# Differential attention: order of work-bank uses within a step, and order of ScalarE's softmax, projection and evacuation work

A Trainium2 kernel in raw Bass, reviewed for correctness before it was run.

## The reference

~~~python
import math
import jax, jax.numpy as jnp
from jax import lax
import numpy as np
D_MODEL = 1024
BATCH = 1
SEQ = 128
DEPTH = 2
DEC_BATCH = 1
DEC_SEQ = 1024
PAST_LEN = 128
GRID_W = 64
N_MIXERS = 2
N_DIFF_LAYERS = (DEPTH + 1) // 2
N_GQA_LAYERS = DEPTH // 2
DIFF_HEADS = 8
DIFF_HEAD_DIM = 64
DIFF_WIDTH = DIFF_HEADS * 2 * DIFF_HEAD_DIM
GQA_HEADS = 16
GQA_KV_HEADS = 4
GQA_GROUP = GQA_HEADS // GQA_KV_HEADS
GQA_HEAD_DIM = 64
GQA_Q_WIDTH = GQA_HEADS * GQA_HEAD_DIM
GQA_KV_WIDTH = GQA_KV_HEADS * GQA_HEAD_DIM
ROPE_DIM = 64
ROPE_THETA = 10000.0
D_FF = 2816
CONV_WIDTH = 3
Q_BLOCK = 128
NORM_EPS = 1e-6
N_MOD = 6
kernel_name = "hybrid_diffattn_gqa_convffn_dit_step"
def rms_norm(x, w):
    xf = x.astype(jnp.float32)
    y = xf * lax.rsqrt(jnp.mean(xf * xf, axis=-1, keepdims=True) + NORM_EPS)
    return (y * w.astype(jnp.float32)).astype(x.dtype)
def axial_rope_tables(n_tokens, dtype):
    n_rows = n_tokens // GRID_W
    row, col = jnp.meshgrid(jnp.arange(n_rows, dtype=jnp.float32),
                            jnp.arange(GRID_W, dtype=jnp.float32), indexing="ij")
    row, col = row.reshape(-1), col.reshape(-1)
    axis_dim = ROPE_DIM // 2
    inv_freq = ROPE_THETA ** (-jnp.arange(0, axis_dim, 2, dtype=jnp.float32) / axis_dim)
    ang_r = row[:, None] * inv_freq
    ang_c = col[:, None] * inv_freq
    ang = jnp.concatenate([ang_r, ang_r, ang_c, ang_c], axis=-1)
    return jnp.cos(ang).astype(dtype), jnp.sin(ang).astype(dtype)
def rotate_half_axial(x):
    a = ROPE_DIM // 2
    h = a // 2
    xr, xc = x[..., :a], x[..., a:]
    rh = lambda u: jnp.concatenate([-u[..., h:], u[..., :h]], axis=-1)
    return jnp.concatenate([rh(xr), rh(xc)], axis=-1)
def apply_rope(x, cos, sin):
    return x * cos + rotate_half_axial(x) * sin
def sweep_query_blocks(block_fn, q):
    *lead, s, d = q.shape
    nb = s // Q_BLOCK
    qb = jnp.moveaxis(q.reshape(*lead, nb, Q_BLOCK, d), -3, 0)
    out = lax.map(block_fn, qb)
    out = jnp.moveaxis(out, 0, -3)
    return out.reshape(*out.shape[:-3], s, out.shape[-1])
def diff_qkv(h, w_qkv, rope):
    b, s, _ = h.shape
    q, k, v = jnp.split(h @ w_qkv, 3, axis=-1)
    heads = lambda t: t.reshape(b, s, DIFF_HEADS, 2 * DIFF_HEAD_DIM).transpose(0, 2, 1, 3)
    q, k, v = heads(q), heads(k), heads(v)
    if rope is not None:
        cos, sin = rope
        def rot(t):
            t5 = t.reshape(b, DIFF_HEADS, s, 2, DIFF_HEAD_DIM)
            return apply_rope(t5, cos[:, None], sin[:, None]).reshape(t.shape)
        q, k = rot(q), rot(k)
    return q, k, v
def diff_attend(q, k, v, lam_params, lam_init, subln_w):
    lp = lam_params.astype(jnp.float32)
    lam = jnp.exp(jnp.sum(lp[0] * lp[1])) - jnp.exp(jnp.sum(lp[2] * lp[3])) + lam_init
    k1, k2 = k[..., :DIFF_HEAD_DIM], k[..., DIFF_HEAD_DIM:]
    scale = DIFF_HEAD_DIM ** -0.5
    def block(qb):
        q1, q2 = qb[..., :DIFF_HEAD_DIM], qb[..., DIFF_HEAD_DIM:]
        p1 = jax.nn.softmax(jnp.einsum("bhqd,bhkd->bhqk", q1, k1).astype(jnp.float32) * scale, axis=-1)
        p2 = jax.nn.softmax(jnp.einsum("bhqd,bhkd->bhqk", q2, k2).astype(jnp.float32) * scale, axis=-1)
        a = (p1 - lam * p2).astype(v.dtype)
        return jnp.einsum("bhqk,bhkd->bhqd", a, v)
    o = sweep_query_blocks(block, q)
    o = rms_norm(o, subln_w) * (1.0 - lam_init)
    b, nh, s, dv = o.shape
    return o.transpose(0, 2, 1, 3).reshape(b, s, nh * dv)
def gqa_qkv(h, w_qkv, q_norm_w, k_norm_w, rope):
    b, s, _ = h.shape
    qkv = h @ w_qkv
    q = qkv[..., :GQA_Q_WIDTH].reshape(b, s, GQA_KV_HEADS, GQA_GROUP, GQA_HEAD_DIM).transpose(0, 2, 3, 1, 4)
    k = qkv[..., GQA_Q_WIDTH:GQA_Q_WIDTH + GQA_KV_WIDTH].reshape(b, s, GQA_KV_HEADS, GQA_HEAD_DIM).transpose(0, 2, 1, 3)
    v = qkv[..., GQA_Q_WIDTH + GQA_KV_WIDTH:].reshape(b, s, GQA_KV_HEADS, GQA_HEAD_DIM).transpose(0, 2, 1, 3)
    q, k = rms_norm(q, q_norm_w), rms_norm(k, k_norm_w)
    if rope is not None:
        cos, sin = rope
        q, k = apply_rope(q, cos, sin), apply_rope(k, cos, sin)
    return q, k, v
def gqa_attend(q, k, v):
    scale = GQA_HEAD_DIM ** -0.5
    def block(qb):
        p = jax.nn.softmax(jnp.einsum("bhgqd,bhkd->bhgqk", qb, k).astype(jnp.float32) * scale, axis=-1)
        return jnp.einsum("bhgqk,bhkd->bhgqd", p.astype(v.dtype), v)
    o = sweep_query_blocks(block, q)
    b, hk, g, s, d = o.shape
    return o.transpose(0, 3, 1, 2, 4).reshape(b, s, hk * g * d)
def conv_ffn(h, w_up, conv_w, conv_b, w_down):
    u = h @ w_up
    s = u.shape[1]
    up = jnp.pad(u, ((0, 0), (1, 1), (0, 0)))
    u = up[:, :s] * conv_w[0] + up[:, 1:s + 1] * conv_w[1] + up[:, 2:s + 2] * conv_w[2] + conv_b
    g, val = jnp.split(u, 2, axis=-1)
    return (jax.nn.silu(g) * val) @ w_down
def adaln_params(cond, mod_w, mod_b):
    m = jax.nn.silu(cond) @ mod_w + mod_b
    return jnp.split(m[:, None, :], N_MOD, axis=-1)
def modulate(x, norm_w, shift, scale):
    return rms_norm(x, norm_w) * (1.0 + scale) + shift
def lambda_init(layer_idx):
    return 0.8 - 0.6 * math.exp(-0.3 * layer_idx)
def setup_inputs(seed: int = 0) -> dict:
    key = jax.random.key(seed)
    ks = jax.random.split(key, 25)
    nrm = lambda k, shape: jax.random.normal(k, shape, jnp.float32)
    dh2 = 2 * DIFF_HEAD_DIM
    return {
        "x_prompt": nrm(ks[0], (BATCH, SEQ, D_MODEL)),
        "x_sample": nrm(ks[1], (DEC_BATCH, DEC_SEQ, D_MODEL)),
        "cache_k_diff": nrm(ks[2], (DEC_BATCH, N_DIFF_LAYERS, DIFF_HEADS, PAST_LEN, dh2)),
        "cache_v_diff": nrm(ks[3], (DEC_BATCH, N_DIFF_LAYERS, DIFF_HEADS, PAST_LEN, dh2)),
        "cache_k_gqa": nrm(ks[4], (DEC_BATCH, N_GQA_LAYERS, GQA_KV_HEADS, PAST_LEN, GQA_HEAD_DIM)),
        "cache_v_gqa": nrm(ks[5], (DEC_BATCH, N_GQA_LAYERS, GQA_KV_HEADS, PAST_LEN, GQA_HEAD_DIM)),
        "c": nrm(ks[6], (DEC_BATCH, D_MODEL)),
        "c_ctx": nrm(ks[7], (D_MODEL,)),
        "mod_w": nrm(ks[8], (DEPTH, D_MODEL, N_MOD * D_MODEL)) * D_MODEL ** -0.5,
        "mod_b": nrm(ks[9], (DEPTH, N_MOD * D_MODEL)) * 0.02,
        "norm_attn": 1.0 + 0.05 * nrm(ks[10], (DEPTH, D_MODEL)),
        "norm_ffn": 1.0 + 0.05 * nrm(ks[11], (DEPTH, D_MODEL)),
        "w_qkv_diff": nrm(ks[12], (N_DIFF_LAYERS, D_MODEL, 3 * DIFF_WIDTH)) * D_MODEL ** -0.5,
        "w_o_diff": nrm(ks[13], (N_DIFF_LAYERS, DIFF_WIDTH, D_MODEL)) * DIFF_WIDTH ** -0.5,
        "lambda_diff": 0.1 * nrm(ks[14], (N_DIFF_LAYERS, 4, DIFF_HEAD_DIM)),
        "subln_diff": 1.0 + 0.05 * nrm(ks[15], (N_DIFF_LAYERS, dh2)),
        "w_qkv_gqa": nrm(ks[16], (N_GQA_LAYERS, D_MODEL, GQA_Q_WIDTH + 2 * GQA_KV_WIDTH)) * D_MODEL ** -0.5,
        "w_o_gqa": nrm(ks[17], (N_GQA_LAYERS, GQA_Q_WIDTH, D_MODEL)) * GQA_Q_WIDTH ** -0.5,
        "q_norm_gqa": 1.0 + 0.05 * nrm(ks[18], (N_GQA_LAYERS, GQA_HEAD_DIM)),
        "k_norm_gqa": 1.0 + 0.05 * nrm(ks[19], (N_GQA_LAYERS, GQA_HEAD_DIM)),
        "w_up": nrm(ks[20], (DEPTH, D_MODEL, 2 * D_FF)) * D_MODEL ** -0.5,
        "conv_w": nrm(ks[21], (DEPTH, CONV_WIDTH, 2 * D_FF)) * CONV_WIDTH ** -0.5,
        "conv_b": nrm(ks[22], (DEPTH, 2 * D_FF)) * 0.02,
        "w_down": nrm(ks[23], (DEPTH, D_FF, D_MODEL)) * D_FF ** -0.5,
        "final_norm": 1.0 + 0.05 * nrm(ks[24], (D_MODEL,)),
    }
def reference(x_prompt, x_sample, cache_k_diff, cache_v_diff, cache_k_gqa, cache_v_gqa, c, c_ctx,
              mod_w, mod_b, norm_attn, norm_ffn, w_qkv_diff, w_o_diff, lambda_diff, subln_diff,
              w_qkv_gqa, w_o_gqa, q_norm_gqa, k_norm_gqa, w_up, conv_w, conv_b, w_down, final_norm):
    def token_mixer(h, l, rope, ctx_kv):
        j = l // N_MIXERS
        if l % N_MIXERS == 0:
            q, k, v = diff_qkv(h, w_qkv_diff[j], rope)
            kk, vv = (k, v) if ctx_kv is None else (jnp.concatenate([ctx_kv[0], k], axis=2),
                                                     jnp.concatenate([ctx_kv[1], v], axis=2))
            o = diff_attend(q, kk, vv, lambda_diff[j], lambda_init(l), subln_diff[j])
            return o @ w_o_diff[j], k, v
        q, k, v = gqa_qkv(h, w_qkv_gqa[j], q_norm_gqa[j], k_norm_gqa[j], rope)
        kk, vv = (k, v) if ctx_kv is None else (jnp.concatenate([ctx_kv[0], k], axis=2),
                                                 jnp.concatenate([ctx_kv[1], v], axis=2))
        o = gqa_attend(q, kk, vv)
        return o @ w_o_gqa[j], k, v
    def layer(x, cond, l, rope, ctx_kv):
        sh_a, sc_a, g_a, sh_f, sc_f, g_f = adaln_params(cond, mod_w[l], mod_b[l])
        o, k, v = token_mixer(modulate(x, norm_attn[l], sh_a, sc_a), l, rope, ctx_kv)
        x = x + g_a * o
        f = conv_ffn(modulate(x, norm_ffn[l], sh_f, sc_f), w_up[l], conv_w[l], conv_b[l], w_down[l])
        return x + g_f * f, k, v
    xp = x_prompt
    kd, vd, kg, vg = [], [], [], []
    for l in range(DEPTH):
        xp, k, v = layer(xp, c_ctx[None, :], l, None, None)
        if l % N_MIXERS == 0:
            kd.append(k); vd.append(v)
        else:
            kg.append(k); vg.append(v)
    y_prompt = rms_norm(xp, final_norm)
    new_k_diff = jnp.stack(kd, axis=1)
    new_v_diff = jnp.stack(vd, axis=1)
    new_k_gqa = jnp.stack(kg, axis=1)
    new_v_gqa = jnp.stack(vg, axis=1)
    xs = x_sample
    rope = axial_rope_tables(xs.shape[1], xs.dtype)
    for l in range(DEPTH):
        j = l // N_MIXERS
        if l % N_MIXERS == 0:
            ctx_kv = (cache_k_diff[:, j], cache_v_diff[:, j])
        else:
            ctx_kv = (cache_k_gqa[:, j], cache_v_gqa[:, j])
        xs, _, _ = layer(xs, c, l, rope, ctx_kv)
    y_sample = rms_norm(xs, final_norm)
    return (y_prompt, y_sample, new_k_diff, new_v_diff, new_k_gqa, new_v_gqa)
_drawn_inputs = setup_inputs
def setup_inputs(seed=0):
    import zlib
    import numpy as np
    out = dict(_drawn_inputs(seed))
    spreads = {}
    factors = {'cache_k_gqa': 5.487, 'cache_v_gqa': 5.064, 'q_norm_gqa': 8.0, 'conv_b': 3.801}
    for name, (base, spread) in spreads.items():
        noise = np.random.default_rng([zlib.crc32(name.encode()), seed]).standard_normal(out[name].shape)
        drawn = base * np.exp(spread * noise) if base else spread * noise
        out[name] = __import__('jax').numpy.asarray(drawn.astype(out[name].dtype))
    for name, factor in factors.items():
        out[name] = (out[name] * factor).astype(out[name].dtype)
    return out
~~~

## The kernel before

This version passed the check below.

Parts that the change does not touch are left out, as marked.

~~~python
from collections import namedtuple
from contextlib import ExitStack
import numpy as np
import concourse.bass as bass
from concourse import mybir
F32 = mybir.dt.float32
F32R = mybir.dt.float32r
ALU = mybir.AluOpType
ACT = mybir.ActivationFunctionType
AX = mybir.AxisListType
P = 128
D = 1024
KC = D // P
NS = 1024
NP = 128
T = NS + NP
TT = T // P
NB = 384
NN = T // NB
PAST = 128
EPS = 1e-6
GRID_W = 64
HEADS = 8
DH = 64
SCALE = DH ** -0.5
KW = PAST + NS + NP
QT = NS // P
NKEY = PAST + NS
D_FF = 2816
FC = D_FF // P
GROUPS = FC // 2
PADT = NS + 1 + NP
WORK = 6
LAMBDA_INIT = 0.2
SH_A, SC_A, G_A, SH_F, SC_F, G_F = (KC * i for i in range(6))
NMOD = 6 * KC
# ... lines 37 to 45 left out
class Ring:
    def __init__(self, before, per_head, names, head):
        self.names = {n: i for i, n in enumerate(names)}
        assert len(self.names) == len(names)
        self.before, self.per_head, self.head = before, per_head, head
        self.index = 0 if head is None else head
# ... lines 52 to 83 left out
def build(nc, a):
# ... lines 85 to 87 left out
    with ctx:
        sb = lambda n, s, d=F32: ctx.enter_context(nc.sbuf_tensor(n, s, d))
        g.PS = ctx.enter_context(nc.psum_tensor("psum", [P, 8, 512], F32))
# ... lines 91 to 101 left out
        g.x_save = nc.dram_tensor("x_save", [P, KC, T], F32, kind="Internal").ap()
# ... lines 103 to 106 left out
        g.oh_save = nc.dram_tensor("oh_save", [HEADS, P, T], F32, kind="Internal").ap()
        g.ol_save = nc.dram_tensor("ol_save", [HEADS, P, T], F32, kind="Internal").ap()
        g.k_save = nc.dram_tensor("k_save", [2, P, 2, KW], F32, kind="Internal").ap()
        g.v_save = nc.dram_tensor("v_save", [2, P, (KW // P) * P], F32, kind="Internal").ap()
        with ExitStack() as s:
            g.x = s.enter_context(nc.sbuf_tensor("x_a", [P, KC, T], F32))
            phase_input(g)
            phase_norm(g, 0)
        for layer in range(2):
            with ExitStack() as s:
                (phase_diff_attention, phase_gqa_attention)[layer](g)
            with ExitStack() as s:
                g.x = s.enter_context(nc.sbuf_tensor(f"x_{layer}", [P, KC, T], F32))
# ... lines 120 to 122 left out
PC_C, PC_CTX, PC_NA, PC_NF, PC_FIN, PC_SUB, PC_QN, PC_KN = 0, 8, 16, 32, 48, 56, 57, 58
PC_MB = P
PC_CW = 2 * P
PC_CB = PC_CW + 2 * 3 * 2 * FC
def scope(g, name, sbufs, sems, shared=None, reused=False):
    s = ExitStack()
    held = {n: s.enter_context(g.nc.sbuf_tensor(f"{name}_{n}", shape, dt)) for n, (shape, dt) in sbufs.items()}
    for n in sems.split():
        if reused:
            held[n] = g.nc.alloc_semaphore(name=f"{name}_{n}")
        elif shared is None:
            held[n] = s.enter_context(g.nc.semaphore(f"{name}_{n}"))
        else:
            if n not in shared:
                shared[n] = g.stack.enter_context(g.nc.semaphore(n))
# ... lines 138 to 142 left out
def phase_input(g):
# ... lines 144 to 152 left out
    with stack, nc.Block() as block:
        @block.sync
        def _(sp):
            sp.wait_ge(b.zeroed, 1)
            R = b.rows
# ... lines 158 to 376 left out
OUT_DMAS = (1, 4)
# ... lines 378 to 395 left out
OUT_LOADS = 16 * 2 * (HEADS - 1)
# ... lines 397 to 400 left out
def store_output(g, pool, b, h, p, last, y, start):
    t0, n = PAIRS[p]
    pieces = 2 * (len(PAIRS) * h + p)
    cols = slice(t0 * P, (t0 + n) * P)
    y = y[:, 0:n * P]
# ... lines 406 to 423 left out
WO_ORDER = [(m, n) for m in range(KC - 2) for n in range(NN)] + [(m, n) for n in range(NN) for m in (KC - 2, KC - 1)]
DN_ORDER = [(m, n) for n in range(NN) for m in range(KC)]
WO_END = {m: max(i for i, (mm, _) in enumerate(WO_ORDER) if mm == m) + 1 for m in range(KC)}
# ... lines 427 to 510 left out
def phase_trunk(g, layer):
# ... lines 512 to 521 left out
    DN = KC * NN
# ... lines 523 to 905 left out
SWAP = 16 * 8
STACK = 16 * 4
# ... lines 908 to 920 left out
        link(dve.tensor_tensor(x[:, s], x[:, s], cos[:, :], ALU.mult))
    elif step == 1:
        link(dve.tensor_tensor(rot, rot, sin[:, :], ALU.mult))
    elif step == 2:
        link(dve.tensor_tensor(x[:, s], x[:, s], rot, ALU.add))
    elif step == 3:
        link(dve.tensor_copy(hi_part[:, 0:width], x[:, 0:width]))
    else:
        link(dve.tensor_tensor(lo_part[:, 0:width], x[:, 0:width], hi_part[:, 0:width].bitcast(F32), ALU.subtract))
def rotate_and_split(link, dve, x, lo_part, hi_part, off, width, cos, sin, rot=None):
    for step in range(ROPE_STEPS):
        rotate_step(step, link, dve, x, lo_part, hi_part, off, width, cos, sin, rot)
ROPE_STEPS = 5
def scores(g, pe, b, m, t):
    spans = [(n, n * NB, NB) for n in range(NN)] if t < QT else [(0, NKEY, P)]
    for n, key, width in spans:
        for q in (b.qsh, b.qsl):
            last = pe.matmul(g.PS[:, 3 * m + n, 0:width], q[:, m, t * P:(t + 1) * P], b.ks[:, m, key:key + width],
                             start=q is b.qsh, stop=q is b.qsl)
    return last
def banks(g, m, t):
    return g.PS[:, 3 * m:3 * m + 3, 0:NB] if t < QT else g.PS[:, 3 * m, 0:P]
def like_banks(row, t):
    return row.rearrange("p (n t) -> p n t", n=NN) if t < QT else row[:, 0:P]
def keys(t):
    return NKEY if t < QT else P
TILES = QT + 1
STEPS = TILES + 1
def groups_of(t):
    return [(0, 3), (3, 3), (6, 3)] if t < QT else [(0, 1)]
PAIRS = [(0, 2), (2, 2), (4, 2), (6, 2), (8, 1)]
def transposes(g, pe, bank, row, c0, n):
    for c in range(n):
        last = pe.transpose(g.PS[:, bank, c * P:(c + 1) * P], row[:, (c0 + c) * P:(c0 + c + 1) * P], g.ident[:, :])
    return last
def value_chunk(t0, c):
    return c if t0 < QT else KW // P - 1
def phase_diff_attention(g):
    nc, a, PS = g.nc, g.a, g.PS
    w = chunks(a.w_qkv_diff[0])
    b, stack = scope(g, "da", {
        "cos": ([P, NS], F32), "sin": ([P, NS], F32),
        "q": ([P, T], F32), "k": ([P, KW], F32), "vt": ([P, T], F32),
        "nqh": ([P, 2, T], F32R), "nql": ([P, 2, T], F32R), "nkh": ([P, 2, KW], F32R), "nkl": ([P, 2, KW], F32R),
        "rk": ([P, NS], F32), "rq": ([P, NS], F32),
        "v": ([P, KW // P, P], F32), "e0": ([P, 2, NKEY], F32), "e1": ([P, NKEY], F32),
        "pt": ([P, TT, 2 * P], F32), "o": ([P, 2, 2 * P], F32), "sq": ([P, 2, 2 * P], F32), "y": ([P, 2, 2 * P], F32),
        "yh": ([P, 2 * P], F32R), "yl": ([P, 2 * P], F32R), "ck": ([P, P], F32), "ko": ([P, P], F32),
        "nb": ([P, 2], F32), "l": ([P, 2], F32), "rl": ([P, 1], F32), "c2": ([P, 1], F32), "el": ([P, TT], F32),
        "ms": ([P, 5, 2], F32), "r": ([P, 5, 2], F32), "wsub": ([P, 1], F32)},
        "tab w_in0 w_in1 w_hi w_lo free0 free1 full s_mm nmax exp prob rope kswap qswap"
        " ck_in cv_in ko_out v_out r_d y_out sub soft y_split wo_in0 wo_in1 wo_hi wo_lo o_in", reused=True)
    free = {WORK: b.free0, WORK + 1: b.free1}
    w_in = [b.w_in0, b.w_in1]
    PROJ = [("k", 0), ("k", 1), ("k", 2), ("q", 0), ("q", 1), ("q", 2), ("v", 0), ("v", 1), ("v", 2)]
    PV_AT, ST_AT, BC_AT = {2: [0], 4: [1], 6: [2], 8: [3], 9: [4]}, {3: [0], 5: [1], 7: [2], 9: [3, 4]}, {4: [0], 6: [1], 8: [2], 9: [3, 4]}
    K_ROPE, Q_ROPE = {4: (0, 1), 5: (2, 3), 6: (4,)}, {7: (0, 1, 2), 8: (3, 4)}
    W_HI_AT = {1: "q", 4: "v", 7: "k"}
    Y0 = 3
    def step_uses(s, ahead):
        u = [("vt", i) for i in range(3)] if s == 0 else [("T", s - 1, i) for i in range(len(groups_of(s - 1)))]
        if ahead and s < len(PROJ):
            u += [("W",) + PROJ[s]]
        u += [("PV", p) for p in PV_AT.get(s, [])]
        u += [("ST", p) for p in ST_AT.get(s, [])]
        if ahead and s in (2, 3):
            u += [("ck",) if s == 2 else ("ko",)]
        u += [("BC", p) for p in BC_AT.get(s, [])]
        return u
    FIRST = [("W", "k", 0), ("W", "k", 1), ("W", "k", 2), ("ck",), ("ko",), ("W", "q", 0), ("W", "q", 1), ("W", "q", 2),
             ("W", "v", 0), ("W", "v", 1), ("W", "v", 2)]
    BODY = [u for s in range(STEPS) for u in step_uses(s, True)]
    LAST = [u for s in range(STEPS) for u in step_uses(s, False)]
    assert len(BODY) % 2 == 0
    AFTER_PV = len(BODY) - BODY.index(("PV", 4)) - 1
    DONE_BEFORE_LAST = len(FIRST) + (HEADS - 1) * len(BODY)
    UNIT = {"k": 0, "q": 1, "v": 2}
    COL = {"q": 0, "k": HEADS, "v": 2 * HEADS}
    Head = namedtuple("Head", "index pair odd")
    def heads(eng, first, body):
        first(Ring(0, 0, FIRST, None))
        with eng.Fori(0, HEADS // 2 - 1) as i:
            for odd in range(2):
                body(Head(2 * i + odd, i, odd), Ring(len(FIRST) + odd * len(BODY), 2 * len(BODY), BODY, i), True, True)
        pair = HEADS // 2 - 1
        body(Head(HEADS - 2, pair, 0), Ring(len(FIRST) + (HEADS - 2) * len(BODY), 0, BODY, 0), True, False)
        body(Head(HEADS - 1, pair, 1), Ring(len(FIRST) + (HEADS - 1) * len(BODY), 0, LAST, 0), False, False)
    def after(h, n):
        return Head(h.index + n, h.pair + (h.odd + n) // 2, (h.odd + n) % 2)
    HEAD0 = Head(0, 0, 0)
    def slot(h, x):
        return (3 * h.odd + UNIT[x]) % 2
    def loaded(h, x):
        return 16 * (3 * h.pair + (3 * h.odd + UNIT[x]) // 2 + 1)
    def unit(h, x):
        return 3 * h.index + UNIT[x]
    with stack, nc.Block() as block:
        @block.sync
        def _(sp):
            def load_w(h, x, fresh=False):
                if not fresh:
                    sp.wait_ge(b.w_lo, unit(h, x) - 1)
                sp.dma_start(g.wr[:, slot(h, x), :, :], w[:, :, bass.ds((COL[x] + h.index) * P, P)]).then_inc(w_in[slot(h, x)], 16)
            def one(ap, h):
                return ap[0, 0, bass.ds(h.index, 1)].rearrange("o s d -> (o s) d")
            def cached_keys(h):
                sp.dma_start(b.ck[:, :], one(a.cache_k_diff, h)).then_inc(b.ck_in, 16)
            def new_keys(h, ring):
                ring.wait_read(sp, free, ("ko",))
                sp.dma_start(one(a.new_k_diff, h), b.ko[:, :]).then_inc(b.ko_out, 16)
            def swap_keys(h, ring):
                used = [] if h is HEAD0 else [(b.rope, 2 * ROPE_STEPS * h.index)]
                wait_both(sp, ring.read(free, ("W", "k", 1)), ring.read(free, ("W", "k", 2)), *used)
                rope_swap(sp, b.rk[:, :], b.k[:, PAST:NKEY], b.kswap)
            def swap_queries(h, ring):
                used = [] if h is HEAD0 else [(b.rope, 2 * ROPE_STEPS * h.index)]
                wait_both(sp, ring.read(free, ("W", "q", 1)), ring.read(free, ("W", "q", 2)), *used)
                rope_swap(sp, b.rq[:, :], b.q[:, 0:NS], b.qswap)
            def first(ring):
                load_w(HEAD0, "k", fresh=True)
                load_w(HEAD0, "q", fresh=True)
                cached_keys(HEAD0)
                sp.dma_start(b.cos[:, :], a.rope_cos).then_inc(b.tab, 16)
# ... lines 1044 to 1049 left out
                load_w(after(HEAD0, 1), "v")
            def body(h, ring, ahead, ahead2):
                if not ahead:
                    sp.wait_ge(b.w_lo, 3 * HEADS)
                    sp.wait_ge(b.full, DONE_BEFORE_LAST)
                    first_out_weights(g, sp, b, 0)
                wait_both(sp, (b.full, ring.before + ring.index * ring.per_head - AFTER_PV), (b.v_out, 16 * h.index + 16))
                sp.dma_start(b.v[:, 0, :], one(a.cache_v_diff, h)).then_inc(b.cv_in, 16)
                ring.wait_read(sp, free, ("vt", 2))
                sp.dma_start(one(a.new_v_diff, h), b.v[:, KW // P - 1, :]).then_inc(b.v_out, 16)
                if not ahead:
                    sp.wait_ge(b.y_out, 32 * len(PAIRS) * (HEADS - 1) + 16)
                    load_outputs(g, sp, b)
                    return
# ... lines 1064 to 1066 left out
                swap_keys(after(h, 1), ring)
                new_keys(after(h, 1), ring)
                if ahead2:
                    load_w(after(h, 2), "q")
                swap_queries(after(h, 1), ring)
                if ahead2:
                    load_w(after(h, 2), "v")
            heads(sp, first, body)
            sp.wait_ge(b.o_in, OUT_LOADS)
            sp.wait_ge(b.ko_out, 16 * HEADS)
            sp.wait_ge(b.v_out, 16 * HEADS + 16)
        @block.scalar
        def _(act):
            def w_hi(h, x):
                act.wait_ge(w_in[slot(h, x)], loaded(h, x))
                act.activation(g.wh[:, slot(h, x), :, :], g.wr[:, slot(h, x), :, :], ACT.Copy).then_inc(b.w_hi, 1)
            def copy_out(ring, use, dst, cols, parts=1, scale=1.0):
                act.wait_ge(b.full, ring.done(use))
                src = PS[:, ring.bank(use), 0:cols]
                act.activation(dst, src.rearrange("p (n t) -> p n t", n=parts) if parts > 1 else src, ACT.Copy, scale=scale)\
                    .then_inc(free[ring.bank(use)], 1)
            def project(ring, x, n):
                dst, off = {"k": (b.k, PAST), "q": (b.q, 0), "v": (b.vt, 0)}[x]
                copy_out(ring, ("W", x, n), dst[:, off + n * NB:off + (n + 1) * NB], NB, scale=SCALE if x == "q" else 1.0)
            def softmax(h, t):
                for m in range(2):
                    e = b.e0[:, t % 2, :] if m == 0 else b.e1[:, :]
                    act.wait_ge(b.nmax, 2 * (TILES * h.index + t) + m + 1)
                    act.activation(like_banks(e, t), banks(g, m, t), ACT.Exp, bias=b.nb[:, m:m + 1],
                                   accum_out=b.l[:, m:m + 1]).then_inc(b.exp, 1)
            def outputs(ring, h, p):
                n = PAIRS[p][1] * P
                if p >= 2:
                    ring.wait_read(act, free, ("BC", p - 2))
                act.wait_ge(b.full, ring.done(("PV", p)))
                act.activation(b.sq[:, p % 2, 0:n], PS[:, ring.bank(("PV", p)), 0:n], ACT.Square)
                copy_out(ring, ("PV", p), b.o[:, p % 2, 0:n], n)
            def others(ring, h, use):
                if use[0] == "PV":
                    outputs(ring, h, use[1])
                if use[0] == "W":
                    project(ring, *use[1:])
                if use[0] == "ck":
                    copy_out(ring, use, b.k[:, 0:PAST], P)
                if use[0] == "ko":
                    if h is not None:
                        act.wait_ge(b.ko_out, 16 * h.index + 16)
                    copy_out(ring, use, b.ko[:, :], P)
            def first(ring):
                w_hi(HEAD0, "k")
                w_hi(HEAD0, "q")
                for use in FIRST:
                    others(ring, None, use)
                    if use == ("W", "k", 2):
                        w_hi(HEAD0, "v")
                    if use == ("W", "q", 2):
                        w_hi(after(HEAD0, 1), "k")
                softmax(HEAD0, 0)
            def body(h, ring, ahead, ahead2):
                for s in range(STEPS):
                    for use in step_uses(s, ahead):
                        if use[0] == "vt":
                            if use[1] == 0:
                                act.wait_ge(b.v_out, 16 * h.index + 16)
                            copy_out(ring, use, b.v[:, 1 + 3 * use[1]:4 + 3 * use[1], :], NB, 3)
                        if use[0] == "T":
                            t, (c0, n) = use[1], groups_of(use[1])[use[2]]
                            dst = b.pt[:, c0:c0 + n, (t % 2) * P:(t % 2 + 1) * P]
                            copy_out(ring, use, dst if n > 1 else dst[:, 0, :], n * P, n)
                    if 0 < s < TILES:
                        softmax(h, s)
                    for use in step_uses(s, ahead):
                        others(ring, h, use)
                    if ahead and s in (1, 4):
                        w_hi(after(h, 1), W_HI_AT[s])
                    if ahead2 and s == 7:
                        w_hi(after(h, 2), "k")
                    if not ahead and s in (2, 3):
                        if s == 2:
                            act.wait_ge(b.full, DONE_BEFORE_LAST)
                        first_out_weights_hi(g, act, b, 0, s - 2)
                if ahead:
                    softmax(after(h, 1), 0)
            heads(act, first, body)
        @block.gpsimd
        def _(pool):
            def w_lo(h, x):
                pool.wait_ge(b.w_hi, unit(h, x) + 1)
                pool.tensor_tensor(g.wl[:, slot(h, x), :, :], g.wr[:, slot(h, x), :, :], g.wh[:, slot(h, x), :, :].bitcast(F32),
                                   ALU.subtract).then_inc(b.w_lo, 1)
            def root(ring, p):
                n = PAIRS[p][1]
                ring.wait_read(pool, free, ("ST", p))
                pool.tensor_tensor(b.r[:, p, 0:n], b.ms[:, p, 0:n], g.half[:, 0:n], ALU.pow).then_inc(b.r_d, 1)
            def store(ring, h, p, last):
                ring.wait_read(pool, free, ("BC", p))
                store_output(g, pool, b, h.index, p, last, b.y[:, (h.odd + p) % 2, :], Y0)
            def first(ring):
                pool.memset(b.v[:, KW // P - 1, :], 0.0).then_inc(b.v_out, 16)
                for i in range(Y0):
                    pool.memset(b.y[:, 0, i:i + 1], 0.0).then_inc(b.y_split, 1)
                pool.dma_start(b.sin[:, :], a.rope_sin).then_inc(b.y_out, 16)
                for x in "kqv":
                    w_lo(HEAD0, x)
                w_lo(after(HEAD0, 1), "k")
            def body(h, ring, ahead, ahead2):
                for s in range(STEPS):
                    for p in ST_AT.get(s, []):
                        root(ring, p)
                    for p in BC_AT.get(s - 1, []):
                        store(ring, h, p, not ahead)
                    if ahead and s in (1, 4):
                        w_lo(after(h, 1), W_HI_AT[s])
                    if ahead2 and s == 7:
                        w_lo(after(h, 2), "k")
                    if not ahead and s in (2, 3):
                        first_out_weights_lo(g, pool, b, s - 2)
                for p in BC_AT[STEPS - 1]:
                    store(ring, h, p, not ahead)
            heads(pool, first, body)
            pool.wait_ge(b.y_split, 2 * len(PAIRS) * HEADS + Y0)
        @block.tensor
        def _(pe):
            def project(ring, h, x, n):
                if n == 0:
                    pe.wait_ge(b.w_lo, unit(h, x) + 1)
                ring.wait_free(pe, free, ("W", x, n))
                linear_bank(g, pe, ring.bank(("W", x, n)), g.wh[:, slot(h, x)], g.wl[:, slot(h, x)], n).then_inc(b.full, 1)
            def do(ring, h, use):
                what, bank = use[0], ring.bank(use)
                if what == "W":
                    return project(ring, after(h, 1) if ring.head is not None else h, *use[1:])
                ring.wait_free(pe, free, use)
                out = PS[:, bank, :]
                if what == "vt":
                    for c in range(3):
                        t = 3 * use[1] + c
                        last = pe.transpose(out[:, c * P:(c + 1) * P], b.vt[:, t * P:(t + 1) * P], g.ident[:, :])
                elif what == "ck":
                    pe.wait_ge(b.ck_in, 16 * (h.index + 1) + 16 if ring.head is not None else 16)
# ... lines 1207 to 1210 left out
                elif what == "T":
                    t, (c0, n) = use[1], groups_of(use[1])[use[2]]
                    if use[2] == 0:
                        pe.wait_ge(b.prob, TILES * h.index + t + 1)
                    last = transposes(g, pe, bank, b.e0[:, t % 2, :], c0, n)
                elif what == "PV":
                    t0, n = PAIRS[use[1]]
                    if use[1] == 0:
                        pe.wait_ge(b.cv_in, 16 * h.index + 16)
                    evacuated = [("T", t, i) for t in range(t0, t0 + n) for i in range(len(groups_of(t)))]
                    evacuated = [u for u in evacuated if ring.bank(u) != bank]
                    if evacuated:
# ... lines 1223 to 1232 left out
                elif what == "BC":
                    p = use[1]
                    pe.wait_ge(b.r_d, len(PAIRS) * h.index + p + 1)
                    for i in range(PAIRS[p][1]):
                        last = pe.matmul(out[:, i * P:(i + 1) * P], b.r[:, p, i:i + 1].to_broadcast([P, P]), g.ident[:, :],
                                         start=True, stop=True)
                last.then_inc(b.full, 1)
            def scores_by_rows(h, t):
# ... lines 1241 to 1243 left out
                if h is not HEAD0:
                    pe.wait_ge(b.exp, 2 * (TILES * h.index + t))
                for n, key, width in spans:
                    for x, (q, k) in enumerate(((b.nqh, b.nkh), (b.nql, b.nkh), (b.nqh, b.nkl))):
# ... lines 1248 to 1253 left out
            def first(ring):
                for use in FIRST:
                    do(ring, HEAD0, use)
                scores_by_rows(HEAD0, 0)
            def body(h, ring, ahead, ahead2):
                for s in range(STEPS):
                    if 0 < s < TILES:
                        scores_by_rows(h, s)
                    for use in step_uses(s, ahead):
                        if ahead and s == STEPS - 1 and use == ("BC", 3):
                            scores_by_rows(after(h, 1), 0)
                        do(ring, h, use)
            heads(pe, first, body)
        @block.vector
        def _(dve):
# ... lines 1269 to 1284 left out
            def maxima(h, t):
                for m in range(2):
                    dve.wait_ge(b.s_mm, 2 * (TILES * h.index + t) + m + 1)
                    dve.reduce_max(b.nb[:, m:m + 1], banks(g, m, t), AX.XY if t < QT else AX.X, negate=True).then_inc(b.nmax, 1)
            def combine(h, t):
                link = Chain(dve, b.soft, 3 * (TILES * h.index + t))
                e0, e1 = b.e0[:, t % 2, 0:keys(t)], b.e1[:, 0:keys(t)]
                dve.wait_ge(b.exp, 2 * (TILES * h.index + t) + 2)
                link(dve.reciprocal(b.rl[:, :], b.l[:, 1:2]))
                link(dve.scalar_tensor_tensor(b.c2[:, :], b.l[:, 0:1], b.rl[:, :], g.lam[:, 0:1], ALU.mult, ALU.mult))
# ... lines 1295 to 1301 left out
            def normalise(ring, h, p):
                n, use = PAIRS[p][1] * P, ("BC", p)
                dve.wait_ge(b.full, ring.done(use))
                dve.wait_ge(b.y_split, 2 * (len(PAIRS) * h.index + p) + Y0 - 2)
                dve.scalar_tensor_tensor(b.y[:, (h.odd + p) % 2, 0:n], b.o[:, p % 2, 0:n], b.wsub[:, :], PS[:, ring.bank(use), 0:n],
                                         ALU.mult, ALU.mult).then_inc(free[ring.bank(use)], 1)
            def first(ring):
# ... lines 1309 to 1312 left out
                maxima(HEAD0, 0)
            def body(h, ring, ahead, ahead2):
                for s in range(TILES):
                    for p in BC_AT.get(s - 1, []):
                        normalise(ring, h, p)
                    if s:
                        maxima(h, s)
                    if ahead and s in K_ROPE:
                        if s == min(K_ROPE):
                            ring.wait_read(dve, free, ("ck",))
                            ring.wait_read(dve, free, ("ko",))
                        rope(after(h, 1), "k", K_ROPE[s])
                    if ahead and s in Q_ROPE:
                        rope(after(h, 1), "q", Q_ROPE[s])
                    combine(h, s)
                    for p in ST_AT.get(s, []):
                        mean_square(ring, p)
                for p in BC_AT[TILES - 1]:
                    normalise(ring, h, p)
                for p in ST_AT[TILES]:
                    mean_square(ring, p)
                for p in BC_AT[TILES]:
                    normalise(ring, h, p)
                if ahead:
                    maxima(after(h, 1), 0)
            heads(dve, first, body)
def gqa_columns(ap, p):
    return ap[:, :, D + p * P:D + (p + 1) * P]
def phase_gqa_keys(g):
    nc, a, PS = g.nc, g.a, g.PS
    w = chunks(a.w_qkv_gqa[0])
    b, stack = scope(g, "gk", {
        "wr": ([P, 2, KC, P], F32), "wh": ([P, 2, KC, P], F32R), "wl": ([P, 2, KC, P], F32R),
        "cos": ([P, NS], F32), "sin": ([P, NS], F32), "k": ([P, KW], F32), "vt": ([P, T], F32), "sq": ([P, T], F32),
        "nkh": ([P, KW], F32R), "nkl": ([P, KW], F32R), "v": ([P, KW // P, P], F32),
        "ck": ([P, P], F32), "ko": ([P, P], F32), "ms": ([P, TT, 2], F32), "r": ([P, TT, 2], F32)},
        "tab w_in0 w_in1 w_hi w_lo mm out ck_in cv_in kt k_d sq_d stat ms_d r_d bc normed ko_t ko_d kswap rope vt_t v_d saved")
    w_in = [b.w_in0, b.w_in1]
    with stack, nc.Block() as block:
# ... lines 1352 to 1383 left out
        def _(act):
# ... lines 1385 to 1389 left out
            for p in range(2):
# ... lines 1391 to 1398 left out
                act.wait_ge(b.mm, 2 * p + 2)
                act.activation(b.vt[:, :].rearrange("p (n t) -> p n t", n=NN), PS[:, 3:6, 0:NB], ACT.Copy).then_inc(b.out, 1)
                if p == 0:
                    w_hi(2)
# ... lines 1403 to 1423 left out
        def _(pe):
            for p in range(2):
# ... lines 1426 to 1451 left out
                for i in range(3):
                    for c in range(3):
                        t = 3 * i + c
                        last = pe.transpose(PS[:, 3 + i, c * P:(c + 1) * P], b.vt[:, t * P:(t + 1) * P], g.ident[:, :])
                    last.then_inc(b.vt_t, 1)
        @block.vector
# ... lines 1458 to 1476 left out
def phase_gqa_attention(g):
# ... lines 1478 to 1489 left out
    PAIR_AT = {2: 0, 4: 1, 6: 2, 8: 3, 9: 4}
    BC0 = 2 * P
    ROPE_AT = 4
    sq = b.nql[:, :].bitcast(F32)
    def step_uses(s, ahead1, ahead2):
        u = []
        if s >= 1:
            u += [("T", s - 1, m, i) for m in range(2) for i in range(len(groups_of(s - 1)))]
        if ahead1 and s == 1:
            u += [("QS",)]
# ... lines 1500 to 1507 left out
    FIRST = [("W", 0), ("W", 1), ("W", 2), ("QS",), ("QB", 0), ("QB", 1), ("QB", 2), ("V", 0), ("V", 1), ("V", 2)]
    BODY, NEXT, LAST = listed(True, True), listed(True, False), listed(False, False)
    assert len(BODY) % 2 == 0
    def chunks_of_q(eng, first, body):
        first(Ring(0, 0, FIRST, None))
        with eng.Fori(0, HEADS - 2) as j:
            body(j, j // 4, Ring(len(FIRST), len(BODY), BODY, j), True, True)
        before = len(FIRST) + (HEADS - 2) * len(BODY)
        body(HEADS - 2, (HEADS - 2) // 4, Ring(before, 0, NEXT, 0), True, False)
        body(HEADS - 1, (HEADS - 1) // 4, Ring(before + len(NEXT), 0, LAST, 0), False, False)
    def next_pair(j):
        return (j + 1) // 4
    with stack, nc.Block() as block:
        @block.sync
        def _(sp):
# ... lines 1523 to 1547 left out
            def body(j, p, ring, ahead1, ahead2):
                if ahead2:
                    load_w(j + 2)
                if ahead1:
                    sp.wait_ge(b.qst, 2 * STACK * j + 2 * STACK)
                    swap(j + 1, ring)
                    sp.wait_ge(b.s_mm, 2 * TILES * j + 2 * TILES)
                    keys_in(j + 1, next_pair(j))
                    sp.wait_ge(b.rope, ROPE_STEPS * j + 2 * ROPE_STEPS)
# ... lines 1557 to 1559 left out
                else:
                    sp.wait_ge(b.w_lo, HEADS)
                    sp.wait_ge(b.full, len(FIRST) + (HEADS - 2) * len(BODY))
                    first_out_weights(g, sp, b, 1)
                    sp.wait_ge(b.y_out, 32 * len(PAIRS) * (HEADS - 1) + 16)
                    load_outputs(g, sp, b)
            chunks_of_q(sp, first, body)
            sp.wait_ge(b.o_in, OUT_LOADS)
        @block.scalar
        def _(act):
# ... lines 1570 to 1572 left out
            def copy_out(ring, use, dst, cols, parts=1):
                act.wait_ge(b.full, ring.done(use))
                src = PS[:, ring.bank(use), 0:cols]
                act.activation(dst, src.rearrange("p (n t) -> p n t", n=parts) if parts > 1 else src, ACT.Copy)\
                    .then_inc(free[ring.bank(use)], 1)
            def project(ring, use):
                copy_out(ring, use, b.q[:, use[1] * NB:(use[1] + 1) * NB], NB)
            def squares(j):
                act.activation(sq, b.q[:, :], ACT.Square).then_inc(b.sq_d, 1)
            def softmax(j, t, m):
                act.wait_ge(b.nmax, 2 * (TILES * j + t) + m + 1)
                act.activation(like_banks(b.e[:, m, t % 2, :], t), banks(g, m, t), ACT.Exp, bias=b.nb[:, m:m + 1],
                               accum_out=b.l[:, t % 4, m:m + 1]).then_inc(b.exp, 1)
            def first(ring):
                w_hi(0)
                for n in range(NN):
                    project(ring, ("W", n))
                for n in (1, 2):
                    ring.wait_read(act, free, ("W", n))
# ... lines 1592 to 1596 left out
            def body(j, p, ring, ahead1, ahead2):
                for s in range(STEPS):
# ... lines 1599 to 1607 left out
                    for m in range(2):
                        for use in uses:
                            if use[0] == "T" and use[2] == m and use[3] != 1:
                                t, (c0, n) = use[1], groups_of(use[1])[use[3]]
                                dst = b.pt[:, m, c0:c0 + n, (t % 2) * P:(t % 2 + 1) * P]
                                copy_out(ring, use, dst if n > 1 else dst[:, 0, :], n * P, n)
                        if s < TILES:
                            softmax(j, s, m)
                    for use in uses:
                        if use[0] == "PV":
                            n = PAIRS[use[1]][1] * P
                            act.wait_ge(b.y_split, 2 * (len(PAIRS) * j + use[1]) + 1)
                            act.wait_ge(b.full, ring.done(use))
                            act.activation(b.y[:, 0:n], PS[:, ring.bank(use), 0:n], ACT.Copy).then_inc(b.pv_out, 1)
                        if use[0] == "W":
                            project(ring, use)
            chunks_of_q(act, first, body)
        @block.gpsimd
        def _(pool):
# ... lines 1627 to 1652 left out
            chunks_of_q(pool, first, body)
            pool.wait_ge(b.y_split, 2 * len(PAIRS) * HEADS + 1)
        @block.tensor
        def _(pe):
            def do(ring, j, use):
# ... lines 1658 to 1672 left out
                elif what == "T":
                    _, t, m, i = use
                    if i == 0:
                        pe.wait_ge(b.exp, 2 * (TILES * j + t) + m + 1)
                    c0, n = groups_of(t)[i]
                    last = transposes(g, pe, bank, b.e[:, m, t % 2, :], c0, n)
                elif what == "PV":
                    t0, n = PAIRS[use[1]]
                    t = t0 + n - 1
                    pe.wait_ge(b.rl_d, len(PAIRS) * j + use[1] + 1)
                    for i in range(n):
                        for m in range(2):
# ... lines 1685 to 1697 left out
            def body(j, p, ring, ahead1, ahead2):
                for s in range(STEPS):
# ... lines 1700 to 1703 left out
                    for m in range(2):
                        if s < TILES:
                            if s:
                                pe.wait_ge(b.exp, 2 * (TILES * j + s) + m - 1)
                            scores(g, pe, b, m, s).then_inc(b.s_mm, 1)
                        for use in uses:
# ... lines 1710 to 1716 left out
        def _(dve):
# ... lines 1718 to 1738 left out
            def body(j, p, ring, ahead1, ahead2):
                for s in range(STEPS):
                    uses = step_uses(s, ahead1, ahead2)
                    for m in range(2):
                        if s < TILES:
                            dve.wait_ge(b.s_mm, 2 * (TILES * j + s) + m + 1)
                            dve.reduce_max(b.nb[:, m:m + 1], banks(g, m, s), AX.XY if s < QT else AX.X, negate=True)\
                                .then_inc(b.nmax, 1)
                        if m == 0 and s in PAIR_AT:
                            t0, n = PAIRS[PAIR_AT[s]]
                            dve.wait_ge(b.exp, 2 * (TILES * j + t0 + n))
                            dve.reciprocal(b.rl[:, 0:n, :], b.l[:, t0 % 4:t0 % 4 + n, :]).then_inc(b.rl_d, 1)
                        for use in uses:
                            if use[0] == "T" and use[2] == m and use[3] == 1:
                                t, (c0, n) = use[1], groups_of(use[1])[use[3]]
                                dve.wait_ge(b.full, ring.done(use))
                                dst, src = b.pt[:, m, c0:c0 + n, (t % 2) * P:(t % 2 + 1) * P], PS[:, ring.bank(use), 0:n * P]
                                dve.tensor_copy(dst, src.rearrange("p (c q) -> p c q", c=n)).then_inc(free[ring.bank(use)], 1)
                    for use in uses:
                        if use[0] == "PV":
                            n = PAIRS[use[1]][1] * P
                            dve.wait_ge(b.pv_out, len(PAIRS) * j + use[1] + 1)
                            dve.tensor_tensor(b.y[:, 0:n], b.y[:, 0:n], PS[:, ring.bank(use), BC0:BC0 + n], ALU.mult)\
                                .then_inc(free[ring.bank(use)], 1)
# ... lines 1763 to 1772 left out
INPUTS = ["x_prompt", "x_sample", "cache_k_diff", "cache_v_diff", "cache_k_gqa", "cache_v_gqa", "c", "c_ctx", "mod_w",
          "mod_b", "norm_attn", "norm_ffn", "w_qkv_diff", "w_o_diff", "lambda_diff", "subln_diff", "w_qkv_gqa",
          "w_o_gqa", "q_norm_gqa", "k_norm_gqa", "w_up", "conv_w", "conv_b", "w_down", "final_norm"]
OUTPUTS = {"y_prompt": (1, NP, D), "y_sample": (1, NS, D), "new_k_diff": (1, 1, 8, NP, P), "new_v_diff": (1, 1, 8, NP, P),
           "new_k_gqa": (1, 1, 4, NP, DH), "new_v_gqa": (1, 1, 4, NP, DH)}
def kernel(**inputs):
# ... lines 1779 to 1783 left out
    tensors = {n: nc.dram_tensor(n, v.shape, F32, kind="ExternalInput").ap() for n, v in arrays.items()}
    for n, shape in OUTPUTS.items():
        tensors[n] = nc.dram_tensor(n, shape, F32, kind="ExternalOutput").ap()
# ... lines 1787 to 1790 left out
~~~

## The change

Each step of the differential-attention loop should give the engines useful work while VectorE is still combining the previous tile's two softmaxes. The next head's projection therefore becomes the first work-bank use of a step, ahead of the transposes that wait for `b.prob`. ScalarE now runs the exponentials of tile s at the top of step s, then evacuates the projection, then the transposed probabilities of tile s-1. The set of uses and their number per head stay as they were.

~~~diff
--- before.py
+++ after.py
@@ -977,11 +977,10 @@
     K_ROPE, Q_ROPE = {4: (0, 1), 5: (2, 3), 6: (4,)}, {7: (0, 1, 2), 8: (3, 4)}
     W_HI_AT = {1: "q", 4: "v", 7: "k"}
     Y0 = 3
     def step_uses(s, ahead):
-        u = [("vt", i) for i in range(3)] if s == 0 else [("T", s - 1, i) for i in range(len(groups_of(s - 1)))]
-        if ahead and s < len(PROJ):
-            u += [("W",) + PROJ[s]]
+        u = [("W",) + PROJ[s]] if ahead and s < len(PROJ) else []
+        u += [("vt", i) for i in range(3)] if s == 0 else [("T", s - 1, i) for i in range(len(groups_of(s - 1)))]
         u += [("PV", p) for p in PV_AT.get(s, [])]
         u += [("ST", p) for p in ST_AT.get(s, [])]
         if ahead and s in (2, 3):
             u += [("ck",) if s == 2 else ("ko",)]
@@ -1123,21 +1122,24 @@
                         w_hi(after(HEAD0, 1), "k")
                 softmax(HEAD0, 0)
             def body(h, ring, ahead, ahead2):
                 for s in range(STEPS):
+                    if 0 < s < TILES:
+                        softmax(h, s)
                     for use in step_uses(s, ahead):
+                        if use[0] == "W":
+                            project(ring, *use[1:])
                         if use[0] == "vt":
                             if use[1] == 0:
                                 act.wait_ge(b.v_out, 16 * h.index + 16)
                             copy_out(ring, use, b.v[:, 1 + 3 * use[1]:4 + 3 * use[1], :], NB, 3)
                         if use[0] == "T":
                             t, (c0, n) = use[1], groups_of(use[1])[use[2]]
                             dst = b.pt[:, c0:c0 + n, (t % 2) * P:(t % 2 + 1) * P]
                             copy_out(ring, use, dst if n > 1 else dst[:, 0, :], n * P, n)
-                    if 0 < s < TILES:
-                        softmax(h, s)
                     for use in step_uses(s, ahead):
-                        others(ring, h, use)
+                        if use[0] != "W":
+                            others(ring, h, use)
                     if ahead and s in (1, 4):
                         w_hi(after(h, 1), W_HI_AT[s])
                     if ahead2 and s == 7:
                         w_hi(after(h, 2), "k")
~~~

## The check

The check is the build for the chip, then a run in the instruction-level simulator with its race detector on. The run must end, and the outputs must be finite and agree with the reference within bounds. The ways it can end:

A. it passes
B. a data race: two accesses to the same memory (SBUF, PSUM or DRAM) that nothing orders, a PSUM bank conflict among them
C. a semaphore race: a wait that different increments can meet, or an increment or clear that is not ordered with a wait and can change what the wait sees
D. deadlock or hang: instructions wait on each other for ever, whether the build finds the cycle, the simulator stops, or the run times out
E. NaN or inf turns up in an output or on the way
F. wrong values: finite, but they differ from the reference by more than the check allows
G. a read of memory that was never written or still holds another tile's data, or an access out of bounds
H. the build refuses the kernel: no space, an operand or instruction that the hardware rules do not allow, or a check of the builder such as low-precision accumulation
I. the chip stops the program with an error

## The review, before the run

**`b.e1` and `b.l`, the least trusted place.** Both are single-buffered. ScalarE's `softmax(h, s)` writes them and VectorE's `combine(h, s-1)` reads them.
- Before, ScalarE first evacuated T(s-1). That gave the chain combine → `b.prob` → PE → `b.full` → ScalarE. The hoist removes it.
- What remains is `act.wait_ge(b.nmax, 2 * (TILES * h.index + t) + m + 1)`. VectorE issues `maxima(h, s)` after `combine(h, s-1)`, so the increment comes from a later instruction of the same in-order engine.
- This holds if a later instruction's increment covers earlier ones on that engine. The passing version already needs that on ScalarE: the `ACT.Square` into `b.sq` has no increment, and only the following `copy_out` publishes it to PE.
- `b.nb` is safe. `maxima(s)` follows `combine(s-1)`, which waits for both exponentials of s-1.

**`b.e0`, two slots.** `softmax(s)` overwrites the slot read by T(s-2). ScalarE waited on `full` for every T(s-2) group in step s-1. At the head boundary, T(7) is evacuated in step 8 and T(8) in step 9, before slots 1 and 0 are rewritten. Safe.

**Ring positions.** BODY still has 54 uses.
- W moves to 0, 4, 8, 14, 20, 26, 31, 37, 42.
- vt is at 1–3; T groups follow their W.
- PV, ST, ck, ko and BC keep 12, 13, 18, 19, 24, 25, 30, 35, 36, 41, 46, 47 and 49–53.
- `AFTER_PV` stays 4 and `DONE_BEFORE_LAST` is unchanged. LAST loses only W, ck and ko, as before.
- All engines derive positions from the same `step_uses`.

**PV after the reorder.** PV0 at 12 shares a bank with T(1,1) at 10, so `ring.wait_free` covers that. T(1,2) at 11 is in the other bank, so the `evacuated` filter keeps it. PV1 (22/23), PV2 (33/34) and PV3 (44/45) work the same way. The exact wait is in lines not shown, but the list's last element is the newest use of the other bank.

**`b.pt` reuse.** T(2) is copied in step 3, after ScalarE saw PV0's `full` in step 2. Safe.

**Deadlock.**
- ScalarE at step s needs `nmax(s)`, which needs `scores(s)`. PE issues those before W(s) and T(s-1).
- PE reaches `scores(s)` after the uses of step s-1. ScalarE's reads for those precede `softmax(s)`. VectorE's reads are `mean_square` in step s-1 and `normalise` just before `maxima(s)`.
- T(s-1,1) needs W(s)'s bank freed; ScalarE frees it right after `softmax(s)`.
- VectorE's rope in step 4 needs `kswap`, hence W k2, evacuated in step 2. Its rope in step 7 needs W q2 (step 5) and, through SP's queue, ko (step 3) and `w_lo` for v (issued at step 4). No cycle.
- W q0 and W v0 wait for `w_lo` from steps 1 and 4, which precede steps 3 and 6. W k0's weights come from step 7 of the previous head, or from `first`.

**Projection buffers.** W k0 now writes `b.k` before the vt copies. The old keys' rope precedes `maxima(h,0)`, on which `softmax(h,0)` already waited. `b.vt` is rewritten from step 6, after its step-0 transposes were evacuated. After FIRST, vt0 is global use 12 and waits for use 10, W v2. Safe.

**`wh` slots.** `w_hi` at steps 1, 4 and 7 follows the evacuation of the slot's last projection (v2 in the previous body, k2 at step 2, q2 at step 5).

**Semaphores.** Each `free[bank]` count stays serial, because PE refills a bank only after its reader. `swap_keys` waits on W k1 and k2 at 4 and 8, one bank; at 7 and 11 they also shared one. ScalarE order covers k0.

**PSUM.** Score banks 0–5 keep their `exp` wait. Each work bank has one reader engine per use.

**Numerics and shapes.** No operand or arithmetic changes. No W is evacuated twice, because the second loop skips it.

Chances: A 86%, B 6%, C 1%, D 4%, E 0.5%, F 1%, G 0.5%, H 0.5%, I 0.5%.

Forecast: A

## The result

The version passed the check. It also gave the right result on a Trainium2 chip.

## An earlier try

An earlier version of this change deadlocked:

~~~text
DeadlockException: Deadlock detected!
simulate(): machine quiescent with 14 timeline(s) still parked — deadlock:
  core 0 I-1220: parked on SemWait { wait: SyncWait { sync_type: semaphore, id: 118, ant_name: Some("da_full"), wait_mode: sem_ge_reg, wait_value: None, wait_reg: Some("Activation_tmp_1217") }, receive_overhead_ns: 8 }
  core 0 I-1222: parked on DeviceAcquire { device: Engine { engine: Activation, component: WAIT_STAGE }, role: OTHER, parts: DeviceParts { mask: 65535, mode: 0 } }
  core 0 I-18950: parked on DeviceAcquire { device: Engine { engine: Pool, component: WAIT_STAGE }, role: OTHER, parts: DeviceParts { mask: 65535, mode: 0 } }
  core 0 I-2155: parked on SemWait { wait: SyncWait { sync_type: semaphore, id: 114, ant_name: Some("da_w_hi"), wait_mode: sem_ge_reg, wait_value: None, wait_reg: Some("Pool_tmp_2152") }, receive_overhead_ns: 35 }
  core 0 I-2876: parked on DeviceAcquire { device: Engine { engine: PE, component: WAIT_STAGE }, role: OTHER, parts: DeviceParts { mask: 65535, mode: 0 } }
[cut]
~~~

From that version to this one:

~~~diff
--- before.py
+++ after.py
@@ -1120,28 +1120,31 @@
                         w_hi(HEAD0, "v")
                     if use == ("W", "q", 2):
                         w_hi(after(HEAD0, 1), "k")
                 softmax(HEAD0, 0)
             def body(h, ring, ahead, ahead2):
                 for s in range(STEPS):
                     if 0 < s < TILES:
                         softmax(h, s)
                     for use in step_uses(s, ahead):
+                        if use[0] == "W":
+                            project(ring, *use[1:])
                         if use[0] == "vt":
                             if use[1] == 0:
                                 act.wait_ge(b.v_out, 16 * h.index + 16)
                             copy_out(ring, use, b.v[:, 1 + 3 * use[1]:4 + 3 * use[1], :], NB, 3)
                         if use[0] == "T":
                             t, (c0, n) = use[1], groups_of(use[1])[use[2]]
                             dst = b.pt[:, c0:c0 + n, (t % 2) * P:(t % 2 + 1) * P]
                             copy_out(ring, use, dst if n > 1 else dst[:, 0, :], n * P, n)
                     for use in step_uses(s, ahead):
-                        others(ring, h, use)
+                        if use[0] != "W":
+                            others(ring, h, use)
                     if ahead and s in (1, 4):
                         w_hi(after(h, 1), W_HI_AT[s])
                     if ahead2 and s == 7:
                         w_hi(after(h, 2), "k")
                     if not ahead and s in (2, 3):
                         if s == 2:
                             act.wait_ge(b.full, DONE_BEFORE_LAST)
                         first_out_weights_hi(g, act, b, 0, s - 2)
                 if ahead:
~~~

## Which parts matter

Each of these was run through the same check:

- the change without its part at lines 981 to 983 (from `u = [("vt", i) for i in range(3)] if s == 0 else [("T", s - 1, i) for `) of the kernel before: passed the check
- the change without its part at lines 1127 to 1128 (from `for use in step_uses(s, ahead):`) of the kernel before: deadlocked ("DeadlockException: Deadlock detected! / simulate(): machine quiescent with 14 timeline(s) still parked — deadlock: /   core 0 I-1220: parked on SemWait { wait: SyncWait { sync_type: semaphore, id: 118, ant_name: Some("da_full"), wait_mode: sem_ge_reg, wait_value: None, wait_reg: Some("Activation_tmp_1217") }, receive_overhead_ns: 8 }")
- the change without its part at lines 1136 to 1139 (from `if 0 < s < TILES:`) of the kernel before: failed with a data race ("PsumBankConflict: PSUM bank conflict (core 0): PE WRITE(psum) and the earlier Activation READ(psum) both use PSUM bank 7, partitions 0-31, and nothing orders them: the earlier instruction is Activation instruction #55 and engine PE is only synchronized with Activation instructions through #53. Two engines may not access one 2048-byte PSUM bank within the same 32-partition quadrant at the same time, reads included and whether or not their bytes overlap (here partitions 0-127 on Activation and 0-127 on PE): the bank is one single-ported RAM per partition a")

## Why

The change keeps the set of work-bank uses and alters two orders: the order of uses within a step, and ScalarE's order of work. Three things have to hold.

**Two work banks, and ScalarE must empty them in an order that PE can feed.** PE runs a step's uses in the order of `step_uses`, and a use waits through `ring.wait_free` until the previous use of its bank has been read. In step 0 the list is now W at 0, then vt0, vt1 and vt2 at 1 to 3. W and vt1 therefore share a bank.

In this version ScalarE's first loop meets W first and runs `project(ring, *use[1:])`, so that bank is free before ScalarE asks for vt1. Steps 1 to 8 have the same shape with T(s-1, i) in place of vt. In steps 1 to 7 the second T group shares W's bank. In step 8 it is again W at 42 and T(7,1) at 44.

The earlier try decides this. Its ScalarE code order in step 0 was: copy vt0, wait on `b.full` for vt1, vt2, and only then `others(ring, h, use)` for W. PE's code order is W, vt0, vt1. PE held back vt1 until W was read. ScalarE would read W only after vt1 and vt2. So ScalarE waited on `da_full` and PE waited on ScalarE. The report's first line, an Activation wait on `da_full`, fits. Pool's wait on `da_w_hi` follows, because `w_hi` comes after that loop.

The run without the part at 1127 to 1128 goes further. The second loop still skips W, so no W is read in a body at all. It deadlocks with the same first line.

**Each W must be read once.** The second loop has `if use[0] != "W":`. Without the part at 1136 to 1139, W is projected in both loops and softmax runs twice. The first projection's increment on `free` already lets PE refill the bank, so the second reads a bank PE may be writing.

The tool reports a PE write against an earlier Activation read in bank 7. Score banks are `3 * m + n`, at most 5, and `WORK = 6`, so this is a work bank. The doubled projection explains it and the doubled softmax does not. In step 0 the repeated read of W would follow vt2, while PE's next use of that bank, W at 4, waits only for vt1's evacuation. That agrees with "only synchronized with Activation instructions through #53" and a read at #55, though those numbers are not counted out here.

**The early softmax.** `softmax(h, s)` overwrites `b.e1` and `b.l`, which `combine(h, s-1)` reads. It no longer follows the evacuation of T(s-1). The remaining order is `act.wait_ge(b.nmax, ...)`: VectorE issues `maxima(h, s)` after `combine(h, s-1)`, so the increment comes from a later instruction of the same engine. For `b.e0` from step 2 on, the slot `s % 2` was last read by T(s-2), whose groups ScalarE evacuated in step s-1; at step 1 it was last read by the previous head's T(7), evacuated in that head's step 8.

This version passes with the race detector on. The version with the old use order and the new ScalarE order passes too, so the check finds no fault in the early softmax under either use order.

**What the evidence leaves open.** The run with the old use order shows that the new order of uses is not needed for correctness. It does not show whether it is faster; no timing is printed. Moving `combine` after `maxima` in VectorE's code would remove the order on `b.e1` and `b.l`; not run. The ring's bank formula and part of the PV wait are in lines left out.

## On a chip

The chip run gave the right result, which covers the timing it happened to have. The Trainium skill's "PSUM — Partial Sum Buffer" says a same-bank collision near the edge of the overlap window can return wrong data without raising the error, so the work-bank order rests on the code's `full` and `free` waits and the race detector, not on one good run.

## The review in hindsight

The forecast was right. The step that decided it is "T(s-1,1) needs W(s)'s bank freed; ScalarE frees it right after `softmax(s)`", which rules out the kind of cycle the earlier try fell into. The closing line "No W is evacuated twice, because the second loop skips it" names the guard whose absence gave the PSUM conflict.

The review also picked out the order that the early softmax removes on `b.e1` and `b.l`. It found the replacement in `b.nmax` and stated the condition it rests on.

One small gap is real. The deadlock section counts the bank cycle only for the T groups. By the use order, the first place it can bite is step 0, where vt1 shares W's bank and there is no softmax in front. The same line of code closes that case, so the conclusion does not change.

## What to carry to other kernels

When the order of uses in a small bank ring changes, write the producer's and the consumer's order side by side. With two banks used in turn, a consumer that leaves one use until it has read the next two deadlocks, because the producer needs that bank for the second of them. When work moves from one loop to another, check that it was both added in the new place and removed from the old: here a missing read stopped the machine, and a doubled read raced with the refill. When an operation is moved ahead of a wait, find the wait that still orders its single-buffered outputs.
